# A change to a kernel

A Trainium2 kernel in raw Bass. Each change is traced through the code before it is run; then its result is given, and at the end why.

## The inputs

From the reference program:

~~~python
D_MODEL = 1024
BATCH = 1
SEQ = 512
DEPTH = 1
CHUNK = 64
EPS = 1e-6
D_RNN = 1024
RNN_BLOCKS = 8
RNN_BW = D_RNN // RNN_BLOCKS
CONV_W = 4
RG_C = 8.0
GLA_HEADS = 4
GLA_DK = 128
GLA_DV = 256
GLA_RANK = 16
GLA_TAU = 16.0
N_EXPERTS = 128
TOP_K = 8
D_EXPERT = 256
D_SHARED = 256
ROUTED_SCALE = 2.5
MOE_BLOCK = 64
IN_SPLITS = (D_RNN, D_RNN, GLA_HEADS * GLA_DK, GLA_HEADS * GLA_DK, GLA_HEADS * GLA_DV, GLA_HEADS * GLA_DV, GLA_RANK, D_MODEL, D_MODEL)
N_IN = 2 * D_RNN + 2 * GLA_HEADS * GLA_DK + 2 * GLA_HEADS * GLA_DV + GLA_RANK + 2 * D_MODEL
kernel_name = 'hybrid_rglru_gla_moe_adaln_encoder'
_drawn_inputs = setup_inputs
def setup_inputs(seed: int = 0) -> dict:
    key = jax.random.key(seed)
    ks = jax.random.split(key, 32)
    L, D = DEPTH, D_MODEL
    def nrm(k, shape, scale):
        return jax.random.normal(k, shape, jnp.float32) * scale
    def gain(k, shape):
        return 1.0 + 0.02 * jax.random.normal(k, shape, jnp.float32)
    a_pow = jax.random.uniform(ks[12], (L, D_RNN), jnp.float32, minval=0.9, maxval=0.999)
    a0 = a_pow ** (1.0 / RG_C)
    rg_lambda = jnp.log(a0) - jnp.log1p(-a0)
    return {
        'x': nrm(ks[0], (BATCH, SEQ, D), 1.0),
        'c': nrm(ks[1], (BATCH, D), 1.0),
        'ada_w': nrm(ks[2], (L, D, 6 * D), 0.5 * D ** -0.5),
        'ada_b': nrm(ks[3], (L, 6 * D), 0.02),
        'norm1_g': gain(ks[4], (L, D)),
        'w_in': nrm(ks[5], (L, D, N_IN), D ** -0.5),
        'conv_w': nrm(ks[6], (L, CONV_W, D_RNN), CONV_W ** -0.5),
        'conv_b': nrm(ks[7], (L, D_RNN), 0.02),
        'rg_wa': nrm(ks[8], (L, RNN_BLOCKS, RNN_BW, RNN_BW), RNN_BW ** -0.5),
        'rg_ba': nrm(ks[9], (L, D_RNN), 0.02),
        'rg_wx': nrm(ks[10], (L, RNN_BLOCKS, RNN_BW, RNN_BW), RNN_BW ** -0.5),
        'rg_bx': nrm(ks[11], (L, D_RNN), 0.02),
        'rg_lambda': rg_lambda,
        'gla_w_up': nrm(ks[13], (L, GLA_RANK, GLA_HEADS * GLA_DK), GLA_RANK ** -0.5),
        'gla_b_up': nrm(ks[14], (L, GLA_HEADS * GLA_DK), 0.02),
        'gla_norm_g': gain(ks[15], (L, GLA_HEADS, GLA_DV)),
        'w_branch_a': nrm(ks[16], (L, D_RNN, D), D_RNN ** -0.5),
        'w_branch_b': nrm(ks[17], (L, GLA_HEADS * GLA_DV, D), (GLA_HEADS * GLA_DV) ** -0.5),
        'w_out': nrm(ks[18], (L, D, D), D ** -0.5),
        'norm2_g': gain(ks[19], (L, D)),
        'router_w': nrm(ks[20], (L, D, N_EXPERTS), D ** -0.5),
        'router_b': nrm(ks[21], (L, N_EXPERTS), 0.01),
        'exp_w_gu': nrm(ks[22], (L, N_EXPERTS, D, 2 * D_EXPERT), D ** -0.5),
        'exp_w_down': nrm(ks[23], (L, N_EXPERTS, D_EXPERT, D), D_EXPERT ** -0.5),
        'shared_w_gu': nrm(ks[24], (L, D, 2 * D_SHARED), D ** -0.5),
        'shared_w_down': nrm(ks[25], (L, D_SHARED, D), D_SHARED ** -0.5),
        'final_g': gain(ks[26], (D,)),
    }
def setup_inputs(seed=0):
    import zlib
    import numpy as np
    out = dict(_drawn_inputs(seed))
    spreads = {}
    factors = {'norm1_g': 3.348,
     'rg_ba': 49.061,
     'rg_bx': 37.958,
     'gla_b_up': 7.915,
     'gla_norm_g': 22.325,
     'final_g': 7.63,
     'conv_b': 4.903,
     'norm2_g': 6.638,
     'router_b': 4.176}
    for name, (base, spread) in spreads.items():
        noise = np.random.default_rng([zlib.crc32(name.encode()), seed]).standard_normal(out[name].shape)
        drawn = base * np.exp(spread * noise) if base else spread * noise
        out[name] = __import__('jax').numpy.asarray(drawn.astype(out[name].dtype))
    for name, factor in factors.items():
        out[name] = (out[name] * factor).astype(out[name].dtype)
    return out
~~~

## The kernel

This version passes the check below. Parts that the changes do not touch are left out, as marked.

~~~python
from contextlib import ExitStack
import concourse.bass as bass
from concourse import mybir
ALU = mybir.AluOpType
ACT = mybir.ActivationFunctionType
F32 = mybir.dt.float32
F32R = mybir.dt.float32r
BF16 = mybir.dt.bfloat16
U32 = mybir.dt.uint32
AX_X = mybir.AxisListType.X
P = 128
T = 512
TT = T // P
D = 1024
KT = D // P
NC = 512
CHUNK = 64
NCHUNK = T // CHUNK
HEADS = 4
DK = 128
DV = 256
RANK = 16
RNN_BLOCKS = 8
CONV_W = 4
RG_C = 8.0
EPS = 1e-6
E = 128
TOP_K = 8
DE = 256
MOE_BLOCKS = (T * TOP_K - E) // P + E
UNROLL, SPAN = 4, 4
SPANS = -(-MOE_BLOCKS // (UNROLL * SPAN))
AHEAD = 3
TABLE = SPANS * SPAN * UNROLL + 2 * UNROLL
HALVES = 3
ROUTED_SCALE = 2.5
BANKS = 8
W_RX, W_RG, W_Q, W_K, W_V, W_OG, W_LR, W_GA, W_GB = 0, 1024, 2048, 2560, 3072, 4096, 5120, 5136, 6160
ADA_AFTER = {("ya", 0): (4, 5), ("ga", 1): (6, 7), ("ya", 1): (8, 9), ("out", 0): (10, 11)}
PIECES = 4
PK = KT // PIECES
SPLITS = 5
# ... lines 43 to 73 left out
        jobs += [(("ada", i), "dve") for i in ADA_AFTER.get(("out", n), ())]
    jobs += [(("u2T", t, g), "act") for t in range(TT) for g in range(2)]
    jobs += [(("router", t), "act") for t in range(TT)]
    jobs += [(("sgu", t), "dve") for t in range(TT)]
    jobs += [("count", "dve"), ("pos", "dve"), ("bstart_col", "dve"), ("bstart_row", "dve"), ("table", "dve")]
    jobs += [(("shT", t), "act") for t in range(TT)]
    jobs += [(("sdown", n, t), "act") for n in range(2) for t in range(TT)]
    return jobs
def layer_program(nc, x, c, ada_w, ada_b, norm1_g, w_in, conv_w, conv_b, rg_wa, rg_ba, rg_wx, rg_bx,
                  rg_lambda, gla_w_up, gla_b_up, gla_norm_g, w_branch_a, w_branch_b, w_out, norm2_g,
                  router_w, router_b, exp_w_gu, exp_w_down, shared_w_gu, shared_w_down, final_g, out):
    jobs = plan()
    J = {name: n for n, (name, _) in enumerate(jobs)}
    emptied_by = [engine for _, engine in jobs]
    emptied_n = [emptied_by[:n + 1].count(emptied_by[n]) for n in range(len(jobs))]
    with ExitStack() as ctx:
        def sb(name, shape, dt=F32, where=ctx):
            return where.enter_context(nc.sbuf_tensor(name, shape, dt))
        def sem(name):
            return ctx.enter_context(nc.semaphore(name))
        psum = ctx.enter_context(nc.psum_tensor("psum", [P, BANKS, NC], F32))
        u2_dram = nc.dram_tensor("u2_rows", (T, D), F32, kind="Internal").ap()
        sum_dram = nc.dram_tensor("expert_sum", (T + P, D), F32, kind="Internal").ap()
        x_tok = sb("x_tok", [P, TT, D])
        ident = sb("ident", [P, P])
        ones = sb("ones", [P, P])
        tri = sb("tri", [P, P], BF16)
        ones_b = sb("ones_b", [P, P], BF16)
        iota_row = sb("iota_row", [P, P])
        block_start = sb("block_start", [P, TABLE])
        eps = sb("eps", [P, 1])
        step_word = sb("step_word", [1, 1])
        dummy_row = sb("dummy_row", [P, 1])
        stat = sb("stat", [P, 8])
        rstd = sb("rstd", [P, 8])
        mods = sb("mods", [P, 8, NC])
        g2_row = mods[:, 6:8, :].rearrange("p a b -> p (a b)")
        row_a = sb("row_a", [P, D])
        tmp_tok = sb("tmp_tok", [P, 2, D])
        ring_place = ExitStack()
        ring = sb("ring", [P, 2, KT, NC], F32, ring_place)
        ring_place.close()
        ew_place = ExitStack()
        ew_hi = sb("ew_hi", [P, 2, 2 * HALVES, D], F32R, ew_place)
        ew_place.close()
        mix_floor = ExitStack()
        sb("mix_floor", [P, 2 * KT, NC], F32, mix_floor)
        mix = ExitStack()
        uT_hi = sb("uT_hi", [P, KT, T], F32R, mix)
        uT_lo = sb("uT_lo", [P, KT, T], F32R, mix)
        w_hi = sb("w_hi", [P, SPLITS, PK, NC], F32R, mix)
        w_lo = sb("w_lo", [P, SPLITS, PK, NC], F32R, mix)
        raw_part = ExitStack()
        oT = sb("oT", [P, KT, T], F32, raw_part)
        gate_w = sb("gate_w", [P, 2, RNN_BLOCKS, P], F32, raw_part)
        raw_part.close()
        o_hi = sb("o_hi", [P, KT, T], F32R, mix)
        o_lo = sb("o_lo", [P, KT, T], F32R, mix)
        hgT = mods[:]
        x_first = mods[:, :, :].rearrange("p (t a) n -> p t (a n)", a=2)
        v_tok = ring[:, 1].rearrange("p (t a) n -> p t (a n)", a=2)
        mT = ring[:, 1]
        er = x_tok[:, 0:2].rearrange("p t (a n) -> p (t a) n", a=2)
        qT = x_tok[:, 2:4].rearrange("p t (a n) -> p (t a) n", a=2)
        tau, xr = er, qT
# ... lines 139 to 155 left out
        CW, CB, BA, BX, LAM, GN = 0, 32, 40, 48, 56, 64
# ... lines 157 to 174 left out
        sel = sb("sel", [P, TT, E], F32, moe)
        slot = sb("slot", [P, TT, E], F32, moe)
        hT_place = ExitStack()
        hT_hi = sb("hT_hi", [P, 2, P], F32R, hT_place)
# ... lines 179 to 182 left out
        top8 = sb("top8", [P, TT, TOP_K], F32, moe)
        w3 = sb("w3", [P, TT, E, 3], BF16, moe)
        n_col = sb("n_col", [P, 8], F32, moe)
        nb_rep = sb("nb_rep", [P, P], BF16, moe)
        over = sb("over", [P, TABLE], BF16, moe)
        expert_of = mods[0:1, 2, 0:TABLE].bitcast(U32)
        live_of = mods[0:1, 3, 0:TABLE].bitcast(U32)
        pick = scores[:, 0:2].bitcast(BF16).rearrange("p a (b n) -> p (a b) n", b=2)
        pick_cols = sb("pick_cols", [P, TT, 5], BF16, moe)
        tok_cols = sb("tok_cols", [P, TT, 2], F32, moe)
        got = sb("got", [P, 8], F32, moe)
        rel = sb("rel", [P, TT, 1], F32, moe)
        row_idx = sb("row_idx", [P, UNROLL, 1], U32, moe)
        order_of = mods[0:1, 4, 0:TABLE].bitcast(U32)
# ... lines 197 to 258 left out
        xg_zero = sem("xg_zero")
        rel_ready = sem("rel_ready")
        pick_ready = sem("pick_ready")
        idx_psum = sem("idx_psum")
        idx_ready = sem("idx_ready")
        gathered = [sem(f"gathered{s}") for s in range(2)]
# ... lines 265 to 288 left out
        def bank(name):
            return psum[:, J[name] % BANKS, :]
        def wait_job(eng, name):
            eng.wait_ge(job_done, J[name] + 1)
        def wait_emptied(eng, name):
            n = J[name]
            eng.wait_ge(act_emptied if emptied_by[n] == "act" else dve_emptied, emptied_n[n])
        class Own:
            def __init__(self, eng, s):
                self.eng, self.s, self.n = eng, s, 0
            def __call__(self, ins):
                self.n += 1
                ins.then_inc(self.s, 1)
            def settle(self):
                self.eng.wait_ge(self.s, self.n)
# ... lines 304 to 316 left out
        C = {name: n for n, (name, _) in enumerate(chunks)}
        split_names = [name for name, _ in chunks if name[0] != "ada"]
        S = {name: n for n, name in enumerate(split_names)}
        def last_job(name):
            kind, n = name
            return (kind, n, TT - 1) if kind in ("v", "out") else (kind, 4 * n + 3)
        def raw(p):
            return ring[:, 0, PK * p:PK * p + PK]
        def place_of(name, p):
            return (PIECES * S[name] + p) % SPLITS
        def split_hi(act, name):
            for p in range(PIECES):
                act.wait_ge(piece_in[p], 16 * (C[name] + 1))
                before = PIECES * S[name] + p - SPLITS
                if before >= 0:
                    m, q = divmod(before, PIECES)
                    if q < PIECES - 1:
                        act.wait_ge(split_used, (PIECES - 1) * m + q + 1)
                    else:
                        wait_job(act, last_job(split_names[m]))
                act.activation(w_hi[:, place_of(name, p)], raw(p), ACT.Copy).then_inc(hi_ready, 1)
        def split_lo(dve, name):
            for p in range(PIECES):
                at = place_of(name, p)
                dve.wait_ge(hi_ready, PIECES * S[name] + p + 1)
                dve.tensor_tensor(w_lo[:, at], raw(p), w_hi[:, at].bitcast(F32), ALU.subtract).then_inc(pieces_done, 1)
        sgu_w = ring[:, 0]
        sdown_w = ring[:, 1, 0:4].rearrange("p (j a) n -> p j (a n)", j=2)
# ... lines 345 to 348 left out
        def ew_source(e, p):
            one = expert_gu[bass.ds(e, 1), :, 2 * D * p:2 * D * p + 2 * D] if p < 2 else expert_dn[bass.ds(e, 1)]
            return one.rearrange("o p n -> p (o n)")
        def ew_place_of(w, order, p):
            return w[:, bass.ds(order % 2, 1), 2 * p:2 * p + 2].rearrange("p o c n -> p (o c n)")
        def ew_raw_of(p):
            return ew_raw[:, 2 * p:2 * p + 2].rearrange("p c n -> p (c n)")
        def gu_of(w, order, k):
            return w[:, bass.ds(order % 2, 1), k // 2, k % 2 * NC:k % 2 * NC + NC].rearrange("p o n -> p (o n)")
        def dn_of(w, order, j, g):
            return w[:, bass.ds(order % 2, 1), 4 + j, g * NC:g * NC + NC].rearrange("p o n -> p (o n)")
        x_rows = x[0].rearrange("(t p) d -> p t d", p=P)
        SMALL = 5
        GU, HT, IDX, Y0 = 2, 3, 4, 5
        moe_bank = lambda n: psum[:, n, :]
        def live_blocks(eng, ask=True):
            with eng.Fori(0, SPANS) as span:
                live_span = eng.value_load(live_of[0:1, bass.ds(span * (SPAN * UNROLL), 1)], min_val=0, max_val=1)
                with eng.If(live_span > 0):
                    with eng.Fori(0, SPAN) as group:
                        i = span * SPAN + group
                        for s in range(UNROLL):
                            b = i * UNROLL + s
                            if not ask:
                                yield i, s, b
                                continue
                            live = eng.value_load(live_of[0:1, bass.ds(b, 1)], min_val=0, max_val=1)
                            with eng.If(live > 0):
                                yield i, s, b
                    eng.nop()
        block = ctx.enter_context(nc.Block())
        @block.sync
        def _(sp):
# ... lines 382 to 393 left out
            for i, s, b in live_blocks(sp, ask=False):
                fresh = sp.value_load(fresh_of[0:1, bass.ds(b, 1)], min_val=0, max_val=1)
                with sp.If(fresh > 0):
                    e = sp.value_load(expert_of[0:1, bass.ds(b, 1)], min_val=0, max_val=E - 1)
                    order = sp.value_load(order_of[0:1, bass.ds(b, 1)], min_val=0, max_val=E)
                    for p in range(HALVES):
                        sp.wait_ge(ew_split, order * HALVES + p + 1)
# ... lines 401 to 408 left out
        def _(pool):
            count = Own(pool, pool_own)
            def own(ins):
                count(ins)
                count.settle()
            own(pool.memset(ident[:], 0.0))
            own(pool.memset(ones[:], 1.0))
            own(pool.memset(ones_b[:], 1.0))
            own(pool.memset(later[:], 1.0))
# ... lines 418 to 421 left out
            own(pool.affine_select(ident[:], ident[:], [[-1, P]], ALU.not_equal, 1.0, base=0, channel_multiplier=1))
            own(pool.affine_select(later[:], later[:], [[-1, P]], ALU.is_gt, 0.0, base=0, channel_multiplier=1))
            own(pool.affine_select(tri[:], tri[:], [[1, P]], ALU.is_gt, 0.0, base=0, channel_multiplier=-1))
            own(pool.memset(in_chunk[0:CHUNK, 0:1], 1.0))
            own(pool.memset(in_chunk[CHUNK:P, 1:2], 1.0))
            own(pool.iota(iota_row[:], [[1, P]], base=0, channel_multiplier=0, allow_small_or_imprecise_dtypes=True))
            own(pool.iota(block_start[:], [[P, TABLE]], base=0, channel_multiplier=0, allow_small_or_imprecise_dtypes=True))
            own(pool.iota(dummy_row[:], [[0, 1]], base=T + 1, channel_multiplier=1, allow_small_or_imprecise_dtypes=True))
            own(pool.memset(later[CHUNK:P, 0:CHUNK], 0.0))
            pool.nop().then_inc(consts_ready, 1)
            wait_job(pool, ("out", 1, TT - 1))
            pool.memset(xg[:], 0.0).then_inc(xg_zero, 1)
            own(pool.iota(tok_cols[:, :, 0:1], [[0, TT], [0, 1]], base=1, channel_multiplier=1, allow_small_or_imprecise_dtypes=True))
            own(pool.iota(tok_cols[:, :, 1:2], [[P, TT], [0, 1]], base=0, channel_multiplier=0, allow_small_or_imprecise_dtypes=True))
            pool.nop().then_inc(xg_zero, 1)
            for t in range(2):
                pool.wait_ge(u2_out[t % 2], 32)
            pool.wait_ge(sum_started, 16)
            pool.wait_ge(xg_zero, 1)
            for s in range(2):
                pool.dma_start(sum_dram[T:T + P], xg[:, 0]).then_inc(scattered, 16)
                pool.wait_ge(scattered, 16 * s + 16)
            pool.wait_ge(tables_ready, 1)
            def step(n):
                if not isinstance(n, int) or n > 0:
                    pool.wait_ge(step_done, n)
                pool.tensor_tensor(step_word[:], ones[0:1, 0:1], ones[0:1, 0:1], ALU.mult).then_inc(step_done, 1)
            def gather(n, s, at):
                pool.wait_ge(idx_ready, n + 1)
                step(at)
                pool.indirect_dma_start(xg[:, s % 2], None, u2_dram, bass.IndirectOffsetOnAxis(row_idx[:, s], 0),
                                        bounds_check=T - 1, oob_is_err=False).then_inc(gathered[s % 2], 16)
            gather(0, 0, 0)
            gather(1, 1, 1)
            pool.wait_ge(xT_psum, 1)
            gather(2, 2, 2)
            for i, s, b in live_blocks(pool):
                pool.wait_ge(xT_psum, b + 2)
                gather(b + AHEAD, (s + AHEAD) % UNROLL, 2 * b + 3)
                pool.wait_ge(scattered, 16 * b + 32)
                pool.wait_ge(y_ready, b + 2)
                pool.wait_ge(add_ready, b + 1)
                step(2 * b + 4)
                pool.indirect_dma_start(sum_dram, bass.IndirectOffsetOnAxis(add_idx[:, s % 2], 0), y_rows[:, s % 2], None,
                                        compute_op=ALU.add, bounds_check=T + P - 1, oob_is_err=True).then_inc(scattered, 16)
            live_n = pool.value_load(live_count[0:1, 0:1], min_val=1, max_val=MOE_BLOCKS)
            pool.wait_ge(scattered, 16 * live_n + 32)
            pool.wait_ge(step_done, 2 * live_n + 3)
            pool.wait_ge(xT_ready, live_n + 2)
            pool.tensor_tensor(step_word[:], ones[0:1, 0:1], ones[0:1, 0:1], ALU.mult).then_inc(experts_done, 1)
        @block.scalar
        def _(act):
            own = Own(act, act_own)
            act.dma_start(c_col[:], c.rearrange("o (k p) -> p (o k)", p=P), allow_slow_non_contiguous=True).then_inc(c_in, 16)
            act.dma_start(x_first, x_rows).then_inc(x_in, 16)
            act.dma_start(vec_rows[CW:CW + 32, :], conv_w[0].rearrange("j (k p) -> (j k) p", p=P)).then_inc(rows_in, 16)
            for at, v in ((CB, conv_b), (BA, rg_ba), (BX, rg_bx), (LAM, rg_lambda)):
                act.dma_start(vec_rows[at:at + 8, :], v.rearrange("o (k p) -> (o k) p", p=P)).then_inc(rows_in, 16)
            act.dma_start(vec_rows[GN:GN + 8, :], gla_norm_g[0].rearrange("h (k p) -> (h k) p", p=P)).then_inc(rows_in, 16)
            act.dma_start(row_a[:], norm1_g.broadcast_to([P, D])).then_inc(small_in, 16)
            act.dma_start(sh1sc1[:].rearrange("p a n -> p (a n)"), ada_b[:, 0:4 * NC].broadcast_to([P, 4 * NC])).then_inc(small_in, 16)
            act.dma_start(wlr[:], k_major(wl)[:, :, W_LR:W_LR + RANK]).then_inc(small_in, 16)
            act.dma_start(wup[0:RANK, :], gla_w_up[0]).then_inc(small_in, 16)
            act.dma_start(wup[RANK:RANK + 1, :], gla_b_up).then_inc(small_in, 16)
            act.dma_start(gate_w[:, 0], rg_wa[0].rearrange("j p n -> p j n")).then_inc(gates_in, 16)
            act.dma_start(gate_w[:, 1], rg_wx[0].rearrange("j p n -> p j n")).then_inc(gates_in, 16)
            act.wait_ge(c_in, 16)
            act.activation(c_col[:], c_col[:], ACT.Silu).then_inc(c_ready, 1)
            act.wait_ge(x_in, 16)
            for t in range(TT):
                if t:
                    act.wait_ge(sums1, t)
# ... lines 494 to 578 left out
            def head_hi(j):
                act.wait_ge(o_raw, j + 1)
                act.activation(o_hi[:, j], (t1, t2)[j % 2], ACT.Copy).then_inc(o_hi_ready, 1)
# ... lines 582 to 593 left out
            for gate, y in (("gb", "yb"), ("ga", "ya")):
                for j in range(KT):
# ... lines 596 to 605 left out
                    if j == 3:
                        if gate == "ga":
                            act.wait_ge(hg_split, KT)
                            act.dma_start(mods[:].rearrange("p a n -> p (a n)"), ada_b[:, 4 * NC:12 * NC].broadcast_to([P, 8 * NC])).then_inc(mods_in, 16)
                        split_hi(act, (gate, 1))
                if gate == "gb":
# ... lines 612 to 622 left out
            split_hi(act, ("out", 1))
            act.dma_start(row_a[:], norm2_g.broadcast_to([P, D])).then_inc(n2_in, 16)
            act.wait_ge(h_res, TT)
            wait_emptied(act, ("ada", 11))
            act.dma_start(router[:], k_major(router_w[0])).then_inc(router_in, 16)
            act.dma_start(bias_row[:], router_b.broadcast_to([P, E])).then_inc(router_in, 16)
            for t in range(TT):
                act.wait_ge(h_res, TT + t + 1)
# ... lines 631 to 639 left out
            for t in range(TT):
                wait_job(act, ("router", t))
                act.activation(scores[:, t], bank(("router", t))[:, 0:E], ACT.Sigmoid).then_inc(act_emptied, 1)
            act.dma_start(row_a[:], final_g.rearrange("(o d) -> o d", o=1).broadcast_to([P, D])).then_inc(fg_in, 16)
            for t in range(TT):
                wait_job(act, ("sgu", t))
# ... lines 646 to 657 left out
            def rows_hi(n, s):
                act.wait_ge(xT_psum, n + 1)
                act.activation(xT_hi[:, s % 2].rearrange("p k n -> p (k n)"), psum[:, 0:2, :].rearrange("p g n -> p (g n)"), ACT.Copy).then_inc(xT_hi_ready, 1)
            def expert_hi(n, pieces):
                fresh = act.value_load(fresh_of[0:1, bass.ds(n, 1)], min_val=0, max_val=1)
                with act.If(fresh > 0):
                    order = act.value_load(order_of[0:1, bass.ds(n, 1)], min_val=0, max_val=E)
                    for p in pieces:
                        act.wait_ge(ew_in[p], order * 16 + 16)
                        act.activation(ew_place_of(ew_hi, order, p), ew_raw_of(p), ACT.Copy).then_inc(ew_hi_ready, 1)
            def silu(n):
                act.wait_ge(gu_done, n + 1)
                if not isinstance(n, int) or n:
                    act.wait_ge(h_ready, n)
                act.activation(gate_h, moe_bank(GU)[:, 0:DE], ACT.Silu).then_inc(silu_done, 1)
# ... lines 673 to 700 left out
        def _(dve):
            own = Own(dve, dve_own)
            tt, ts, stt = dve.tensor_tensor, dve.tensor_scalar, dve.scalar_tensor_tensor
            wait_job(dve, "vectors")
            dve.tensor_copy(vec[:], bank("vectors")[:, 0:72]).then_inc(dve_emptied, 1)
            dve.wait_ge(small_in, 16 * SMALL)
            def ada_sum(i, acc):
                c0 = C[("ada", i)]
                if i in (2, 3) or i >= 6:
                    wait_job(dve, ("ada", i - 2))
                for p in range(PIECES):
# ... lines 712 to 715 left out
                    else:
                        own(ts(acc, raw(p)[:, 0], c_col[:, 0:1], None, ALU.mult))
                    own.settle()
                    stt(acc, raw(p)[:, 1], c_col[:, PK * p + 1:PK * p + 2], acc, ALU.mult, ALU.add).then_inc(pieces_done, 1)
            def ada_row(i, row):
                wait_job(dve, ("ada", i))
                tt(row, bank(("ada", i)), row, ALU.add).then_inc(dve_emptied, 1)
# ... lines 723 to 733 left out
            def u_lo(t):
                for g in range(2):
                    dve.wait_ge(u_hi, 2 * t + g + 1)
                    at = uT_lo[:, 4 * g:4 * g + 4, t * P:(t + 1) * P]
                    tt(at, bank(("uT", t, g)).rearrange("p (k n) -> p k n", k=4),
                       uT_hi[:, 4 * g:4 * g + 4, t * P:(t + 1) * P].bitcast(F32), ALU.subtract).then_inc(dve_emptied, 1)
            for t in range(TT):
                if t >= 2:
# ... lines 742 to 745 left out
                if t == 0:
                    dve.wait_ge(lr_split, 1)
                    tt(wlr_lo[:], wlr[:], wlr_hi[:].bitcast(F32), ALU.subtract).then_inc(lr_split, 1)
                else:
                    u_lo(t - 1)
# ... lines 751 to 756 left out
            for t in range(TT):
                dve.wait_ge(log_ready, t + 1)
                stt(la[:, t], la[:, t], 0.0, er[:, t], ALU.min, ALU.subtract).then_inc(la_ready, 1)
            dve.wait_ge(sp_ready, 1)
            own(stt(sp4[:, 0:8], vec[:, LAM:LAM + 8], 0.0, sp4[:, 0:8], ALU.min, ALU.subtract))
            own.settle()
            ts(sp4[:, 8:16], sp4[:, 0:8], -RG_C / 2, None, ALU.mult).then_inc(sp_ready, 1)
            split_lo(dve, ("v", 1))
            split_lo(dve, ("k", 0))
# ... lines 766 to 789 left out
            for n in range(2):
                for q in range(4):
# ... lines 792 to 794 left out
                    tap = lambda d: vec[:, CW + 8 * (CONV_W - 1 - d) + j:CW + 8 * (CONV_W - 1 - d) + j + 1]
                    own(ts(xr[:, q], rx, tap(0), vec[:, CB + j:CB + j + 1], ALU.mult, ALU.add))
                    for d in range(1, CONV_W):
                        own.settle()
# ... lines 799 to 808 left out
                for q in range(4):
                    j = 4 * n + q
                    dve.wait_ge(sqrt_ready, j + 1)
                    own(ts(t1, tau[:, q], 1.0, None, ALU.add))
                    own.settle()
                    own(dve.reciprocal(t1, t1))
                    own.settle()
                    own(stt(t2, tmpT[:, q], 2.0, t1, ALU.mult, ALU.mult))
                    own(ts(tau[:, q], t1, 2.0, -1.0, ALU.mult, ALU.add))
                    own.settle()
                    own(dve.memset(t2[:, 0:1], 1.0))
# ... lines 820 to 830 left out
            def head_lo(j):
                dve.wait_ge(o_hi_ready, j + 1)
                tt(o_lo[:, j], (t1, t2)[j % 2], o_hi[:, j].bitcast(F32), ALU.subtract).then_inc(o_split, 1)
            for j in range(KT):
                h = j // 2
# ... lines 836 to 860 left out
            for j in range(KT):
                dve.wait_ge(hg_hi, j + 1)
                tt(o_lo[:, j], hgT[:, j], o_hi[:, j].bitcast(F32), ALU.subtract).then_inc(hg_split, 1)
            split_lo(dve, ("ya", 0))
            def merged_lo(j):
                dve.wait_ge(m_hi, j + 1)
                tt(uT_lo[:, j], mT[:, j], uT_hi[:, j].bitcast(F32), ALU.subtract).then_inc(m_split, 1)
            wait_emptied(dve, ("yb", KT - 1))
            for j in range(KT):
# ... lines 870 to 899 left out
            for n in range(2):
                for t in range(TT):
# ... lines 902 to 904 left out
                    if n == 0 and t == 0:
                        dve.wait_ge(m_ready, KT)
                        dve.wait_ge(x_in, 32)
                    if n or t:
                        dve.wait_ge(h_res, TT * n + t)
                    tt(t1, bank(("out", n, t)), mods[:, n], ALU.mult).then_inc(dve_emptied, 1)
# ... lines 911 to 931 left out
            for t in range(TT):
# ... lines 933 to 936 left out
                own.settle()
                own(dve.match_replace(slot[:, t], top8[:, t], sel[:, t], -3e38))
                own.settle()
                own(tt(mask[:, t], slot[:, t], sel[:, t], ALU.not_equal))
                own.settle()
                dve.tensor_copy(mask_b[:, t], mask[:, t]).then_inc(mask_ready, 1)
# ... lines 943 to 947 left out
                own.settle()
                own(ts(w_left[:, t], w_left[:, t], got[:, t:t + 1], ROUTED_SCALE, ALU.mult, ALU.mult))
                own.settle()
            for i in range(3):
                own(dve.tensor_copy(w3[:, :, :, i], w_left[:]))
                own.settle()
                if i < 2:
                    own(tt(w_left[:], w_left[:], w3[:, :, :, i], ALU.subtract))
                    own.settle()
            for t in range(TT):
# ... lines 958 to 962 left out
            wait_emptied(dve, "count")
            own(ts(n_col[:, 4:8], block_start[:, 0:TT], n_col[:, 0:1], None, ALU.is_lt))
            own.settle()
            own(dve.tensor_reduce(n_col[:, 1:2], n_col[:, 4:8], AX_X, ALU.add))
            own.settle()
            ts(nb_rep[:], ones_b[:], n_col[:, 1:2], None, ALU.mult).then_inc(nb_ready, 1)
            wait_job(dve, "pos")
            dve.tensor_copy(slot[:].rearrange("p t e -> p (t e)"), bank("pos")).then_inc(dve_emptied, 1)
            wait_job(dve, "bstart_col")
            tt(n_col[:, 3:4], bank("bstart_col")[:, 0:1], n_col[:, 1:2], ALU.add).then_inc(dve_emptied, 1)
            wait_emptied(dve, "bstart_col")
            own(ts(n_col[:, 3:4], n_col[:, 3:4], float(P), None, ALU.mult))
            own.settle()
            wait_job(dve, "bstart_row")
            ts(sel[:, 0], bank("bstart_row")[:, 0:E], float(P), 1.0, ALU.mult, ALU.add).then_inc(dve_emptied, 1)
            wait_emptied(dve, "bstart_row")
            ts(over[:], block_start[:], n_col[:, 3:4], None, ALU.is_ge).then_inc(over_ready, 1)
            for t in range(TT):
                own(tt(slot[:, t], slot[:, t], sel[:, 0], ALU.add))
            own.settle()
            own(tt(slot[:], slot[:], mask[:], ALU.mult))
            own.settle()
            own(ts(slot[:], slot[:], -1.0, None, ALU.add))
            wait_job(dve, "table")
            own(ts(live_row, bank("table")[0:1, 0:TABLE], float(E), None, ALU.is_lt))
            own.settle()
            own(dve.tensor_reduce(n_col[0:1, 2:3], live_row, AX_X, ALU.add))
            own.settle()
            own(dve.tensor_copy(live_count[:], n_col[0:1, 2:3]))
            own(ts(live_of[0:1, :], bank("table")[0:1, 0:TABLE], float(E), None, ALU.is_lt))
            ts(expert_row[:, 0:TABLE], bank("table")[0:1, 0:TABLE], float(E - 1), None, ALU.min).then_inc(dve_emptied, 1)
            wait_emptied(dve, "table")
            own(dve.tensor_copy(expert_of, expert_row[:, 0:TABLE]))
            own(dve.memset(fresh_row[:, 0:1], 1.0))
            own(tt(fresh_row[:, 1:TABLE], expert_row[:, 1:TABLE], expert_row[:, 0:TABLE - 1], ALU.not_equal))
            own.settle()
            own(tt(fresh_row[:, 0:TABLE], fresh_row[:, 0:TABLE], live_row, ALU.mult))
            own.settle()
            own(dve.tensor_copy(fresh_of, fresh_row[:, 0:TABLE]))
            own.settle()
            own(dve.tensor_tensor_scan(live_row, fresh_row[:, 0:TABLE], fresh_row[:, 0:TABLE], -1.0, ALU.add, ALU.bypass))
            own.settle()
            own(dve.tensor_copy(order_of, live_row))
            dve.wait_ge(xg_zero, 2)
            own(dve.tensor_copy(pick_cols[:, :, 0:2], tok_cols[:]))
            own.settle()
            dve.nop().then_inc(tables_ready, 1)
            def pick_rows(n):
                e = dve.value_load(expert_of[0:1, bass.ds(n, 1)], min_val=0, max_val=E - 1)
                if not isinstance(n, int) or n:
                    dve.wait_ge(idx_psum, n)
                ts(rel[:], slot[:, :, bass.ds(e, 1)], block_start[:, bass.ds(n, 1)], None, ALU.subtract).then_inc(rel_ready, 1)
                dve.tensor_copy(pick_cols[:, :, 2:5], w3[:, :, bass.ds(e, 1), :].rearrange("p t o w -> p t (o w)")).then_inc(pick_ready, 1)
                dve.wait_ge(rel_ready, n + 1)
                tt(pick, iota_row[:].unsqueeze(1).broadcast_to([P, TT, P]), rel[:].broadcast_to([P, TT, P]), ALU.is_equal).then_inc(pick_ready, 1)
            def find_rows(n, s):
                dve.wait_ge(idx_psum, n + 1)
                dve.tensor_copy(got[:, 0:5], moe_bank(IDX)[:, 0:5]).then_inc(found, 1)
                dve.wait_ge(found, 4 * n + 1)
                stt(got[:, 5:6], got[:, 0:1], -1.0, got[:, 1:2], ALU.add, ALU.add).then_inc(found, 1)
                dve.wait_ge(found, 4 * n + 2)
                stt(got[:, 6:7], got[:, 5:6], 0.0, dummy_row[:], ALU.is_lt, ALU.mult).then_inc(found, 1)
                stt(row_w[:, s:s + 1], got[:, 2:3], got[:, 3:4], got[:, 4:5], ALU.add, ALU.add).then_inc(found, 1)
                dve.wait_ge(found, 4 * n + 4)
                tt(row_idx[:, s], got[:, 5:6], got[:, 6:7], ALU.add).then_inc(idx_ready, 1)
            def rows_lo(n, s):
                dve.wait_ge(xT_hi_ready, n + 1)
                tt(xT_lo[:, s % 2].rearrange("p k n -> p (k n)"), psum[:, 0:2, :].rearrange("p g n -> p (g n)"),
                   xT_hi[:, s % 2].rearrange("p k n -> p (k n)").bitcast(F32), ALU.subtract).then_inc(xT_ready, 1)
            def expert_lo(n, pieces):
                fresh = dve.value_load(fresh_of[0:1, bass.ds(n, 1)], min_val=0, max_val=1)
                with dve.If(fresh > 0):
                    order = dve.value_load(order_of[0:1, bass.ds(n, 1)], min_val=0, max_val=E)
                    for p in pieces:
                        dve.wait_ge(ew_hi_ready, order * HALVES + p + 1)
                        tt(ew_place_of(ew_lo, order, p), ew_raw_of(p), ew_place_of(ew_hi, order, p).bitcast(F32), ALU.subtract).then_inc(ew_split, 1)
            def gated_up(n):
                dve.wait_ge(silu_done, n + 1)
                if not isinstance(n, int) or n:
                    dve.wait_ge(hT_psum, n)
                tt(h_tok, gate_h, moe_bank(GU)[:, DE:2 * DE], ALU.mult).then_inc(h_ready, 1)
            dve.nop().then_inc(ew_split, HALVES)
            for n in range(AHEAD):
                pick_rows(n)
                find_rows(n, n)
            pick_rows(AHEAD)
            expert_lo(0, (0, 1))
            rows_lo(0, 0)
            rows_lo(1, 1)
            expert_lo(0, (2,))
            expert_lo(1, (0,))
            gated_up(0)
            expert_lo(1, (1,))
            for i, s, b in live_blocks(dve):
                dve.wait_ge(hT_hi_ready, b + 1)
                tt(hT_lo[:].rearrange("p j n -> p (j n)"), moe_bank(HT)[:, 0:2 * P], hT_hi[:].rearrange("p j n -> p (j n)").bitcast(F32), ALU.subtract).then_inc(hT_ready, 1)
                dve.wait_ge(y_ready, b + 1)
                find_rows(b + AHEAD, (s + AHEAD) % UNROLL)
                dve.wait_ge(scattered, 16 * b + 16)
                dve.tensor_copy(add_idx[:, s % 2], row_idx[:, s]).then_inc(add_ready, 1)
                rows_lo(b + 2, s)
                pick_rows(b + AHEAD + 1)
                expert_lo(b + 1, (2,))
                expert_lo(b + 2, (0,))
                gated_up(b + 1)
                expert_lo(b + 2, (1,))
            dve.wait_ge(sum_in, 16)
            for t in range(TT):
                own2 = tt(sum_tok[:, t], sum_tok[:, t], g2_row, ALU.mult)
                own(own2)
                own.settle()
                tt(x_tok[:, t], x_tok[:, t], sum_tok[:, t], ALU.add).then_inc(h2_res, 1)
            dve.wait_ge(fg_in, 16)
            for t in range(TT):
                dve.wait_ge(roots3, t + 1)
                own(dve.reciprocal(rstd[:, t:t + 1], rstd[:, t:t + 1]))
                own.settle()
                stt(x_tok[:, t], x_tok[:, t], rstd[:, t:t + 1], row_a[:], ALU.mult, ALU.mult).then_inc(out_ready, 1)
        @block.tensor
        def _(pe):
            def start_job(name):
                n = J[name]
                if n >= BANKS:
                    wait_emptied(pe, jobs[n - BANKS][0])
            def end_job(ins):
                ins.then_inc(job_done, 1)
            def product(name, lhs, rhs, dst=None, tiles=KT):
                start_job(name)
                dst = bank(name) if dst is None else dst
                for k in range(tiles):
                    mm = pe.matmul(dst, lhs(k), rhs(k), start=(k == 0), stop=(k == tiles - 1))
                end_job(mm)
            def turn(name, src, tiles):
                start_job(name)
                for i, k in enumerate(tiles):
                    mm = pe.transpose(bank(name)[:, i * P:(i + 1) * P], src(k), ident[:])
                end_job(mm)
# ... lines 1100 to 1115 left out
            def feature_major(name, acts_hi=uT_hi, acts_lo=uT_lo):
                split_jobs(name, [(name[0], j) for j in range(4 * name[1], 4 * name[1] + 4)], acts_hi, acts_lo, False)
            def token_major(name, names, acts_hi=uT_hi, acts_lo=uT_lo):
                split_jobs(name, names, acts_hi, acts_lo, True)
            def ada_product(i, acc):
                start_job(("ada", i))
                pe.wait_ge(pieces_done, PIECES * C[("ada", i)] + PIECES)
                end_job(pe.matmul(bank(("ada", i)), ones[:], acc, start=True, stop=True))
            pe.wait_ge(consts_ready, 1)
            pe.wait_ge(rows_in, 16 * 6)
# ... lines 1126 to 1175 left out
            for n in range(2):
                feature_major(("rx", n))
                if n == 0:
                    for h in range(HEADS):
                        pe.wait_ge(sq_ready, h + 1)
                        product(("ss", h), lambda k: ones[:], lambda k: tmpT[:, 2 * (h % 2) + k], tiles=2)
                    pe.wait_ge(gates_in, 32)
                for j in range(4 * n, 4 * n + 4):
# ... lines 1184 to 1203 left out
            for t in range(TT):
                pe.wait_ge(u2_ready, t + 1)
                for g in range(2):
                    turn(("u2T", t, g), lambda k: tmp_tok[:, t % 2, k * P:(k + 1) * P], range(4 * g, 4 * g + 4))
            pe.wait_ge(router_in, 32)
            for t in range(TT):
                wait_emptied(pe, ("u2T", t, 1))
                product(("router", t), lambda k: u2T[:, k, t * P:(t + 1) * P], lambda k: router[:, k], dst=bank(("router", t))[:, 0:E])
            pe.wait_ge(shared_in[0], 16)
            for t in range(TT):
                product(("sgu", t), lambda k: u2T[:, k, t * P:(t + 1) * P], lambda k: sgu_w[:, k])
            pe.wait_ge(mask_ready, TT)
            product("count", lambda t: mask_b[:, t], lambda t: ones_b[:, 0:1], dst=bank("count")[:, 0:1], tiles=TT)
            start_job("pos")
            for t in range(TT):
                for i in range(t + 1):
                    mm = pe.matmul(bank("pos")[:, t * E:(t + 1) * E], tri[:] if i == t else ones_b[:], mask_b[:, i], start=(i == 0), stop=(i == t))
            end_job(mm)
            pe.wait_ge(nb_ready, 1)
            product("bstart_col", lambda k: tri[:], lambda k: nb_rep[:, 0:1], dst=bank("bstart_col")[:, 0:1], tiles=1)
            product("bstart_row", lambda k: nb_rep[:], lambda k: tri[:], dst=bank("bstart_row")[:, 0:E], tiles=1)
            pe.wait_ge(over_ready, 1)
            product("table", lambda k: ones_b[:, 0:1], lambda k: over[:], dst=bank("table")[0:1, 0:TABLE], tiles=1)
            for t in range(TT):
                wait_emptied(pe, ("sgu", t))
                turn(("shT", t), lambda k: sh_tok[:, t, k * P:(k + 1) * P], range(2))
            pe.wait_ge(shared_in[1], 16)
            wait_emptied(pe, ("shT", TT - 1))
            for n in range(2):
                for t in range(TT):
                    product(("sdown", n, t), lambda k: shT[:, k, t * P:(t + 1) * P], lambda k: sdown_w[:, k, n * NC:(n + 1) * NC], tiles=2)
            def find(n):
                pe.wait_ge(pick_ready, 2 * n + 2)
                if not isinstance(n, int) or n:
                    pe.wait_ge(idx_ready, n)
                for t in range(TT):
                    mm = pe.matmul(moe_bank(IDX)[:, 0:5], pick[:, t], pick_cols[:, t], start=(t == 0), stop=(t == TT - 1))
                mm.then_inc(idx_psum, 1)
            def turn_rows(n, s, uses):
                pe.wait_ge(gathered[s % 2], uses)
                if not isinstance(n, int) or n:
                    pe.wait_ge(xT_ready, n)
                for k in range(KT):
                    mm = pe.transpose(moe_bank(k // 4)[:, (k % 4) * P:(k % 4 + 1) * P], xg[:, s % 2, bass.ds(k, P, KT)], ident[:])
                mm.then_inc(xT_psum, 1)
            def gate_up(n, s, order):
                pe.wait_ge(xT_ready, n + 1)
                pe.wait_ge(ew_split, order * HALVES + HALVES + 2)
                for k in range(KT):
                    for m, (w, rows) in enumerate(((ew_hi, xT_hi), (ew_lo, xT_hi), (ew_hi, xT_lo))):
                        mm = pe.matmul(moe_bank(GU), rows[:, s % 2, k], gu_of(w, order, k),
                                       start=(k == 0 and m == 0), stop=(k == KT - 1 and m == 2))
                mm.then_inc(gu_done, 1)
            pe.wait_ge(act_emptied, emptied_by.count("act"))
            pe.wait_ge(dve_emptied, emptied_by.count("dve"))
            pe.wait_ge(tables_ready, 1)
            for n in range(AHEAD):
                find(n)
            turn_rows(0, 0, 16)
            turn_rows(1, 1, 16)
            first = pe.value_load(order_of[0:1, 0:1], min_val=0, max_val=E)
            gate_up(0, 0, first)
            for i, s, b in live_blocks(pe):
                order = pe.value_load(order_of[0:1, bass.ds(b, 1)], min_val=0, max_val=E)
                after = pe.value_load(order_of[0:1, bass.ds(b + 1, 1)], min_val=0, max_val=E)
                pe.wait_ge(h_ready, b + 1)
                for j in range(2):
                    mm = pe.transpose(moe_bank(HT)[:, j * P:(j + 1) * P], h_tok[:, bass.ds(j, P, 2)], ident[:])
                mm.then_inc(hT_psum, 1)
                find(b + AHEAD)
                turn_rows(b + 2, s, 16 * (2 * i + (s + 2) // 2) + 16)
                gate_up(b + 1, s + 1, after)
# ... lines 1276 to 1284 left out
_INS = ["x", "c", "ada_w", "ada_b", "norm1_g", "w_in", "conv_w", "conv_b", "rg_wa", "rg_ba", "rg_wx", "rg_bx",
        "rg_lambda", "gla_w_up", "gla_b_up", "gla_norm_g", "w_branch_a", "w_branch_b", "w_out", "norm2_g",
        "router_w", "router_b", "exp_w_gu", "exp_w_down", "shared_w_gu", "shared_w_down", "final_g"]
def kernel(**inputs):
# ... lines 1289 to 1294 left out
    for name in _INS:
        a = _np.ascontiguousarray(inputs[name])
        arrays[f"in_{name}"] = a
        args.append(nc.dram_tensor(f"in_{name}", a.shape, _mybir.dt.from_np(a.dtype), kind="ExternalInput").ap())
    result = nc.dram_tensor("result", (1, T, D), _mybir.dt.float32, kind="ExternalOutput").ap()
# ... lines 1300 to 1303 left out
~~~

## The check

Each version is built for the chip and then run in the instruction-level simulator with its race detector on. The run must end, and the outputs must be finite and agree with the reference within bounds. A version can fail by a data race, a semaphore race, a deadlock, NaN or inf, wrong values, a read of memory that it has not written, or a refusal by the build. The simulator fills memory that was never written with NaN and refuses most reads of bytes that still belong to an earlier tile.

## Change 1, to the kernel above

~~~diff
--- before.py
+++ after.py
@@ -451,13 +451,26 @@
                 step(at)
                 pool.indirect_dma_start(xg[:, s % 2], None, u2_dram, bass.IndirectOffsetOnAxis(row_idx[:, s], 0),
                                         bounds_check=T - 1, oob_is_err=False).then_inc(gathered[s % 2], 16)
+            def pick_rows(n):
+                e = pool.value_load(expert_of[0:1, bass.ds(n, 1)], min_val=0, max_val=E - 1)
+                if not isinstance(n, int) or n:
+                    pool.wait_ge(idx_psum, n)
+                pool.tensor_tensor(rel[:], slot[:, :, bass.ds(e, 1)], block_start[:, bass.ds(n, 1)].unsqueeze(1).broadcast_to([P, TT, 1]), ALU.subtract).then_inc(rel_ready, 1)
+                pool.tensor_copy(pick_cols[:, :, 2:5], w3[:, :, bass.ds(e, 1), :].rearrange("p t o w -> p t (o w)")).then_inc(pick_ready, 1)
+                pool.wait_ge(rel_ready, n + 1)
+                pool.tensor_tensor(pick, iota_row[:].unsqueeze(1).broadcast_to([P, TT, P]), rel[:].broadcast_to([P, TT, P]), ALU.is_equal).then_inc(pick_ready, 1)
+            pick_rows(0)
+            pick_rows(1)
             gather(0, 0, 0)
+            pick_rows(2)
             gather(1, 1, 1)
+            pick_rows(AHEAD)
             pool.wait_ge(xT_psum, 1)
             gather(2, 2, 2)
             for i, s, b in live_blocks(pool):
                 pool.wait_ge(xT_psum, b + 2)
                 gather(b + AHEAD, (s + AHEAD) % UNROLL, 2 * b + 3)
+                pick_rows(b + AHEAD + 1)
                 pool.wait_ge(scattered, 16 * b + 32)
                 pool.wait_ge(y_ready, b + 2)
                 pool.wait_ge(add_ready, b + 1)
@@ -1007,14 +1020,6 @@
             own(dve.tensor_copy(pick_cols[:, :, 0:2], tok_cols[:]))
             own.settle()
             dve.nop().then_inc(tables_ready, 1)
-            def pick_rows(n):
-                e = dve.value_load(expert_of[0:1, bass.ds(n, 1)], min_val=0, max_val=E - 1)
-                if not isinstance(n, int) or n:
-                    dve.wait_ge(idx_psum, n)
-                ts(rel[:], slot[:, :, bass.ds(e, 1)], block_start[:, bass.ds(n, 1)], None, ALU.subtract).then_inc(rel_ready, 1)
-                dve.tensor_copy(pick_cols[:, :, 2:5], w3[:, :, bass.ds(e, 1), :].rearrange("p t o w -> p t (o w)")).then_inc(pick_ready, 1)
-                dve.wait_ge(rel_ready, n + 1)
-                tt(pick, iota_row[:].unsqueeze(1).broadcast_to([P, TT, P]), rel[:].broadcast_to([P, TT, P]), ALU.is_equal).then_inc(pick_ready, 1)
             def find_rows(n, s):
                 dve.wait_ge(idx_psum, n + 1)
                 dve.tensor_copy(got[:, 0:5], moe_bank(IDX)[:, 0:5]).then_inc(found, 1)
@@ -1043,9 +1048,7 @@
                 tt(h_tok, gate_h, moe_bank(GU)[:, DE:2 * DE], ALU.mult).then_inc(h_ready, 1)
             dve.nop().then_inc(ew_split, HALVES)
             for n in range(AHEAD):
-                pick_rows(n)
                 find_rows(n, n)
-            pick_rows(AHEAD)
             expert_lo(0, (0, 1))
             rows_lo(0, 0)
             rows_lo(1, 1)
@@ -1061,7 +1064,6 @@
                 dve.wait_ge(scattered, 16 * b + 16)
                 dve.tensor_copy(add_idx[:, s % 2], row_idx[:, s]).then_inc(add_ready, 1)
                 rows_lo(b + 2, s)
-                pick_rows(b + AHEAD + 1)
                 expert_lo(b + 1, (2,))
                 expert_lo(b + 2, (0,))
                 gated_up(b + 1)
~~~

### Trace

1. Hunks in order.
 - Hunk one adds a Pool `pick_rows`. It reads `expert_of`, `slot`, `block_start`, `w3` and `iota_row`. It writes `rel`, `pick_cols[:, :, 2:5]` and `pick`, waits on `idx_psum` and `rel_ready`, and increments `rel_ready` and `pick_ready`.
 - The same hunk adds calls for blocks 0, 1, 2 and 3 among the first gathers, and `pick_rows(b + AHEAD + 1)` after the gather in the loop.
 - Hunk two deletes the Vector definition.
 - Hunk three deletes its four prologue calls.
 - Hunk four deletes its loop call.

2. Operands. The old subtract was a `tensor_scalar` with `block_start` as a pointer scalar. The new one is a `tensor_tensor`: `slot[:, :, bass.ds(e, 1)]` is [128, 4, 1], and `block_start[:, bass.ds(n, 1)].unsqueeze(1).broadcast_to([P, TT, 1])` goes [128, 1] to [128, 1, 1] to [128, 4, 1] with a zero step. `rel` is [P, TT, 1]. The shapes agree, and the value is still slot minus block start in fp32. `tensor_copy` moves [128, 4, 3] bf16 to bf16. The compare has [128, 4, 128] on both inputs, and `pick` is `scores[:, 0:2]` seen as bf16: 2 x 128 fp32 become 4 x 128 bf16. GpSimd may not touch PSUM, as the Trainium skill says under "GPSIMD Engine Reference", so each operand needs a look: `slot`, `pick_cols` and `rel` come from `sb`, `block_start` and `iota_row` likewise, and `scores` and `w3` are SBUF data viewed or copied directly. None is a bank. The skill names tensor_tensor and tensor_copy as Pool work; whether `is_equal` is open to it the skill does not say. Nothing accumulates here, and 0/1 is exact in bf16.

3. Who wrote the sources before Pool's first read? Pool passes `pool.wait_ge(tables_ready, 1)` before the helper. Vector increments that semaphore in a nop, and a nop alone is no completion signal. Just before it stands `own.settle()`, which waits for every Vector instruction counted by `own`. These include the last `slot` write, the `w3` copies, `expert_of` and `pick_cols[:, :, 0:2]`. `iota_row` and `block_start` are Pool's own, settled at the start. Earlier readers of `scores` on Vector lie partly in lines 943 to 947, but the later settles and the printed chain through `w_left` to `w3` follow them. The sources are in place.

4. Are there Pool-to-Pool hazards? The Q7 cores are not held together between instructions. `rel` is written and read on the same partitions, and in any case `pool.wait_ge(rel_ready, n + 1)` stands between. For n=1, rewriting `rel` could meet the compare of n=0: the wait `idx_psum >= 1` needs `find(0)`, which waited `pick_ready >= 2`, so both the copy and the compare of block 0 are complete. For n=4 the same chain reads `idx_psum >= 4`, `find(3)`, `pick_ready >= 8`. Each picked block adds exactly 2, and the PE threshold 2n+2 needs both. No other engine increments these two semaphores after the deletion.

5. Can Pool overwrite `pick` or `pick_cols` while TensorE reads them? `find(n-1)` attaches `idx_psum` to its last matmul, and MATMULs complete in order. `pick_rows(n)` waits for count n before any write. For n=0 there is no earlier reader.

6. Prologue by hand, looking for a cycle.
 - Pool: `pick_rows(0)` gives `pick_ready`=2. PE, after its emptied counts and `tables_ready`, runs `find(0)`: `idx_psum`=1. None of the printed waits toward those emptied counts needs the new Pool code.
 - Vector: `find_rows(0)` gives `idx_ready`=1. Pool: `pick_rows(1)` gives 4, then `gather(0, 0, 0)` with `idx_ready >= 1`.
 - PE `find(1)` needs 4 and `idx_ready` 1; `idx_psum`=2. Pool `pick_rows(2)` gives 6; `gather(1)` needs `idx_ready` 2, from `find_rows(1)`.
 - PE `find(2)` gives 3; Pool `pick_rows(3)` gives 8; `turn_rows(0)` has `gathered[0]`=16 and gives `xT_psum` 1; `gather(2)` finds `idx_ready` 3.
 Would `pick_rows(1)` ahead of `gather(0)` block? It needs only `find(0)`, which needs no gather. It does not.

7. Loop, b=0. Pool waits `xT_psum >= 2`, from `turn_rows(1)`, whose gather is already issued and whose `xT_ready` 1 comes from `rows_lo(0)`. `gather(3)` needs `idx_ready` 4. PE `find(3)` needs `pick_ready` 8 (met) and `idx_ready` 3 (met), so `idx_psum`=4. Vector reaches `find_rows(3)` after `y_ready >= 1`. Pool's scatter at b=0 wants `y_ready >= 2`, so the first count is not this block's Pool work; its increment is in omitted lines that the diff does not touch. Then `pick_rows(4)` waits `idx_psum >= 4`, met, and gives 10. It stands before the scatter waits.

8. Middle trip, b=5. PE `find(8)` needs `pick_ready` 18, from `pick_rows(8)` in Pool's trip 4. There it stands after `gather(7)`, which needs `xT_psum` 6 (`turn_rows(5)`, PE trip 3) and `idx_ready` 8 (`find_rows(7)`, Vector trip 4, fed by `find(7)` in PE trip 4). Reaching trip 4 needs Pool's trip 3 scatter: `y_ready` 5, `add_ready` 4, `scattered` 80, all from trip 3 or earlier. Every edge goes back in trips or forward in the order within one, so no loop closes.

9. Last trip, b=L-1. Pool makes `pick_rows(L+3)` after `idx_psum >= L+3`, supplied by `find(L+2)` in the same trip. It reads one entry past the last find, as Vector did. `TABLE` carries 2 x 4 spare entries, so index L+3 is inside. No PE find consumes it. Could a later user of that memory overlap it? Pool's closing `tensor_tensor(...).then_inc(experts_done, 1)` is on the same queue behind it, and each core finishes its share in order, so its completion covers the unused pick.

10. What did Vector lose? The deleted `idx_psum >= n` in the loop was b+4, and `find_rows(b + AHEAD)` still waits `idx_psum >= b+4` in the same trip; in the prologue `find_rows(2)` keeps the 3. The deleted `rel_ready` wait also proved earlier Vector instructions complete. Does a follower read their output? `expert_lo` reads `ew_raw` and `ew_hi` under `ew_hi_ready`; `gated_up` reads ScalarE and PE data under `silu_done`. `add_idx` reads `row_idx` of block b: `find_rows(b+1)` waited `idx_psum >= b+2`, which required `idx_ready >= b+1`. `got` is guarded by `found` and the same `idx_psum` chain. Rewriting `row_idx` slot 3 at b=4 follows its copy at b=3 through `h_ready` and `idx_psum`: `gated_up(4)` stands behind the copy, PE trip 4 waits for it before `find(7)`, and `find_rows(7)` waits for that find; and `gather(3)` landed before `turn_rows(3)`, PE trip 1, reaching Vector through `xT_hi_ready`.

11. Neighbours on Pool. `step` writes only `step_word`; its counts 2b+3 and 2b+4 are untouched, since the picks do not increment `step_done`. The gather in flight reads `row_idx` and writes `xg`, neither touched by the picks; the scatter reads `add_idx` and `y_rows`. Sharing the SBUF port with Vector costs time, not values.

12. Weighing. The riskiest new access is Pool's rewrite of `pick` and `pick_cols` beside TensorE's reads, and `pool.wait_ge(idx_psum, n)` closes it. The Pool legality of `is_equal` with a broadcast and register offsets is the remaining doubt, followed by the omitted lines. The forecast is that the version passes.

Verdict before the run: it passes the check (chance of passing: 82 in 100).

### Result

The version was refused by the build.

~~~text
AssertionError: tensor_tensor on nc.gpsimd: is_equal with in0 dt.float32, in1 dt.float32 and out dt.bfloat16 has no Pool-engine datapath: with a floating-point out the Pool engine runs only pow, or add, subtract and mult on floating-point inputs (neuron-cc: NCC_IBIR766 "the Pool engine only supports pow/add/subtract/mult for float TensorTensor", or NCC_IXCG966 / NCC_IXCG083 when in0 is a 32- or 64-bit integer); use nc.vector.tensor_tensor
  line 1302, in kernel: layer_program(nc, *args, result)
  line 408, in layer_program: @block.gpsimd
  line 462, in _: pick_rows(0)
  line 461, in pick_rows: pool.tensor_tensor(pick, iota_row[:].unsqueeze(1).broadcast_to([P, TT, P]), rel[:].broadcast_to([P, TT, P]), ALU.is_equal).then_inc(pick_ready, 1)
~~~

## Trying a fix

Steps 2 and 12 of the trace left the legality of `is_equal` on Pool as a doubt; the message settles it. With a floating-point output, a Pool `tensor_tensor` runs only pow, or add, subtract and mult on floating-point inputs. The line that change 1 added, `pool.tensor_tensor(pick, ...)`, compares fp32 `iota_row` with fp32 `rel` into bf16 `pick`. The build stops there, at the first call, `pick_rows(0)`. The added subtract and `tensor_copy` were already accepted in that call, and no other printed Pool `tensor_tensor` compares. A repair has to produce `pick` with an instruction that the build accepts, once per block, after `rel` and before `find(n)`. Vector ran this very instruction before, so only the compare returns there. `rel_ready` carries the handover, and Pool keeps the expert lookup, the subtract and the weight copy.

~~~diff
--- before.py
+++ after.py
@@ -458,6 +458,4 @@
                 pool.tensor_tensor(rel[:], slot[:, :, bass.ds(e, 1)], block_start[:, bass.ds(n, 1)].unsqueeze(1).broadcast_to([P, TT, 1]), ALU.subtract).then_inc(rel_ready, 1)
                 pool.tensor_copy(pick_cols[:, :, 2:5], w3[:, :, bass.ds(e, 1), :].rearrange("p t o w -> p t (o w)")).then_inc(pick_ready, 1)
-                pool.wait_ge(rel_ready, n + 1)
-                pool.tensor_tensor(pick, iota_row[:].unsqueeze(1).broadcast_to([P, TT, P]), rel[:].broadcast_to([P, TT, P]), ALU.is_equal).then_inc(pick_ready, 1)
             pick_rows(0)
             pick_rows(1)
@@ -1021,4 +1019,7 @@
             own.settle()
             dve.nop().then_inc(tables_ready, 1)
+            def match_rows(n):
+                dve.wait_ge(rel_ready, n + 1)
+                tt(pick, iota_row[:].unsqueeze(1).broadcast_to([P, TT, P]), rel[:].broadcast_to([P, TT, P]), ALU.is_equal).then_inc(pick_ready, 1)
             def find_rows(n, s):
                 dve.wait_ge(idx_psum, n + 1)
@@ -1049,5 +1050,7 @@
             dve.nop().then_inc(ew_split, HALVES)
             for n in range(AHEAD):
+                match_rows(n)
                 find_rows(n, n)
+            match_rows(AHEAD)
             expert_lo(0, (0, 1))
             rows_lo(0, 0)
@@ -1065,4 +1068,5 @@
                 dve.tensor_copy(add_idx[:, s % 2], row_idx[:, s]).then_inc(add_ready, 1)
                 rows_lo(b + 2, s)
+                match_rows(b + AHEAD + 1)
                 expert_lo(b + 1, (2,))
                 expert_lo(b + 2, (0,))
~~~

Pool no longer holds the compare into `pick`. `pick_ready` still gains two per block, one from each engine, and `find(n)` waits for both. Pool rewrites `rel` only after `idx_psum` proves that find, hence after Vector's read. Vector's new wait in trip b needs Pool past its scatter of trip b-1, whose waits come from earlier work, so no cycle appears. The risk left is a race that the build refusal hid in the moved reads or in omitted lines; it looks small. Chance of passing: 86 in 100.

The patched version passed the check.

The run confirms that the compare was the refused instruction and that the handover over `rel_ready` is ordered, in the simulator and not on a chip. The patch cures the fault. It gives up part of the move: Vector again runs the [128, 4, 128] compare and, in each live trip, waits for Pool's subtract before `expert_lo` and `gated_up`. No run tried another place for `match_rows`. The claim that no cycle appears rests in part on `y_ready`, whose increments are in left-out lines.

## Why change 1 failed

Whether Pool can run a `tensor_tensor` depends on the ALU operation and the dtypes together, and that rule comes from the build's message. Before the change these lines were protected by their engine: the compare was a `tt` on Vector, which the build accepts. The arithmetic and the shapes did not change with the move.

The trace in hindsight. Step 2 went wrong. It took `tensor_tensor` and `tensor_copy` as Pool work by name, left `is_equal` open, and went on to the values. Step 12 kept this as a doubt but still forecast a pass. Legality was taken from the opcode name, not from opcode, ALU operation and dtypes together. The printed code held a warning: before the change every printed Pool `tensor_tensor` is a `mult` on `ones`, and Pool's printed compares appear only inside `affine_select`. That hints at the limit without proving it, so the rule has to be known beforehand.

The synchronisation argument of steps 4 to 11 was not tested by the refused version, since no program was built. The patched version keeps Pool's place for the subtract and the copy, and passes, but its compare runs on Vector, so it does not test the argument for a compare on Pool.

To carry over. When an elementwise instruction moves from Vector to Pool, check the ALU operation together with the input and output dtypes: by the message, a `tensor_tensor` with a floating-point output runs there only as pow, or as add, subtract or mult on floating-point inputs, so a compare such as `is_equal` is refused.
